# A change to a kernel

A Trainium2 kernel in raw Bass. Each change is traced through the code before it is run; then its result is given, and at the end why.

## The inputs

From the reference program:

~~~python
D_MODEL = 1024
BATCH = 1
SEQ = 1024
DEPTH = 2
BLOCK = 128
A_WIDTH = D_MODEL // 2
A_HEAD_DIM = 64
A_HEADS = A_WIDTH // A_HEAD_DIM
A_KV_HEADS = A_HEADS // 4
WINDOW = 128
B_WIDTH = D_MODEL - A_WIDTH
SSM_GROUP = 16
SSM_GROUPS = B_WIDTH // SSM_GROUP
SSM_STATE = 64
DT_MIN = 0.001
DT_MAX = 0.1
C_WIDTH = D_MODEL
C_HEADS = A_HEADS
C_HEAD_DIM = C_WIDTH // C_HEADS
C_KV_HEADS = C_HEADS // 4
IDX_HEADS = 8
IDX_DIM = 64
TOPK_MAX = 256
NUM_BUCKETS = 32
REL_MAX_DIST = 1024
EPS = 1e-6
NEG_INF = -1e30
EVEN_SPLITS = (A_WIDTH, A_KV_HEADS * A_HEAD_DIM, A_KV_HEADS * A_HEAD_DIM, A_WIDTH, B_WIDTH, B_WIDTH)
ODD_SPLITS = (C_WIDTH, C_KV_HEADS * C_HEAD_DIM, C_KV_HEADS * C_HEAD_DIM, C_WIDTH,
              IDX_HEADS * IDX_DIM, IDX_DIM, IDX_HEADS)
N_EVEN = (DEPTH + 1) // 2
N_ODD = DEPTH // 2
DEPTH_2 = 1
D_PLE = 256
D_MIX = 2 * D_MODEL
D_SSM = D_MIX // 2
D_CONF = D_MIX - D_SSM
SSM_HEAD_DIM = 64
SSM_HEADS = D_SSM // SSM_HEAD_DIM
SSM_GROUPS_2 = 2
CHUNK = 128
def setup_inputs(seed=0):
    out = dict(first_inputs(seed))
    for name, value in second_inputs(seed + 1).items():
        if name != "x":
            out[name + "_2"] = value
    return out
def setup_inputs(seed=0):
    import zlib
    import numpy as np
    out = dict(_drawn_inputs(seed))
    spreads = {}
    factors = {'norm_g': 3.657,
     'ev_q_norm_g': 8.0,
     'ev_k_norm_g': 8.0,
     'ev_sinks': 6.021,
     'ev_ssm_log_dt': 3.846,
     'ev_ssm_a_re': 8.0,
     'ev_ssm_a_im': 3.855,
     'ev_ssm_b_re': 5.034,
     'ev_ssm_b_im': 5.046,
     'ev_ssm_c_re': 5.084,
     'ev_ssm_c_im': 5.119,
     'ev_glu_b': 8.0,
     'od_q_norm_g': 8.0,
     'od_k_norm_g': 8.0}
    for name, (base, spread) in spreads.items():
        noise = np.random.default_rng([zlib.crc32(name.encode()), seed]).standard_normal(out[name].shape)
        drawn = base * np.exp(spread * noise) if base else spread * noise
        out[name] = __import__('jax').numpy.asarray(drawn.astype(out[name].dtype))
    for name, factor in factors.items():
        out[name] = (out[name] * factor).astype(out[name].dtype)
    return out
~~~

## The kernel

This version passes the check below. Parts that the changes do not touch are left out, as marked.

~~~python
import math
import numpy as np
import concourse.bass as bass
from concourse import mybir
F32 = mybir.dt.float32
BF16 = mybir.dt.bfloat16
F32R = mybir.dt.float32r
I32 = mybir.dt.int32
ALU = mybir.AluOpType
ACT = mybir.ActivationFunctionType
AX = mybir.AxisListType
T = 1024
# ... lines 13 to 22 left out
def _chunks():
# ... lines 24 to 33 left out
    se += wide("z", 4) + t("cg", 8) + wide("so", 4) + out("sc", 4)
    se += [("pp0", 2, 512), ("pp1", 2, 512)] + out("pg", 4)
# ... lines 36 to 39 left out
TWICE = ("eo", "oo", "sc", "pg")
# ... lines 41 to 78 left out
KINDS = {
    **dict.fromkeys(("xt", "on", "xs", "ys", "xe"), "turn"), **dict.fromkeys(("ln0", "ln1", "ln2"), "ln"),
    **dict.fromkeys(("h1", "h2", "h3", "h4", "res", "part"), "h"), **dict.fromkeys(("strip", "bias", "att", "neg"), "swa"),
    **dict.fromkeys(("qi", "ki", "wi", "score", "rel", "causal", "qg", "zs", "count", "bits", "pick"), "idx"),
    **dict.fromkeys(("u", "q", "v", "g", "ov", "og", "hn"), "proj"), **dict.fromkeys(("y", "ssm"), "glu"),
    **dict.fromkeys(("iota128", "iota9", "rb", "cleared", "pads"), "const"), **dict.fromkeys(("dt", "ad"), "dt"),
    **dict.fromkeys(("pp", "p", "en"), "end"),
    **{f"x{i}": f"in{i}" for i in range(8)}, **{f"y_in{i}": f"in{i}" for i in range(4)}, "gb_in0": "in4", "gb_in1": "in5", "ga_in": "in6",
    "x_again0": "in7", "x_again1": "in0", "h1_again0": "in3", "h1_again1": "in4",
    **{f"emb{i}": f"in{i}" for i in range(3)}, **{f"cv_in{i}": f"in{i}" for i in range(4)}, "res_back0": "in4", "res_back1": "in3", **{f"so_in{i}": f"in{i}" for i in range(8)},
    "p_in": "back0", "ln1_p0": "back1", "ln1_p1": "cv_out0", "ln2_p0": "out1", "ln2_p1": "out2",
    **{f"z_out{i}": f"out{i}" for i in range(6)}, **{f"u_out{i}": f"out{i}" for i in range(4)},
    **{f"y_out{i}": f"out{4 + i}" for i in range(2)}, "og_out0": "out0", "og_out1": "out4",
    "h1_out0": "out1", "h1_out1": "out2", "res_out0": "out3", "res_out1": "out2", **{f"{n}{i}": f"back{i}" for n in ("s5_U", "od_gate", "z_back") for i in range(2)},
    **{f"cg_out{i}": f"out{4 + i}" for i in range(2)},
}
class Engine:
    def __init__(self, eng):
        self.e, self.waited = eng, {}
    def wait_ge(self, sem, value):
        if sem is not None and self.waited.get(sem.name, 0) < value:
            self.e.wait_ge(sem, value)
            self.waited[sem.name] = value
class Ring:
    def __init__(self, k, name, items, after=None):
        self.k, self.name, self.items, self.n = k, name, items, 0
        self.after, self.holder = after or [None] * len(items), [None] * len(items)
# ... lines 106 to 114 left out
    def freed(self, *use):
        before = self.k.known.get(("before", self.name) + use, ("first", 0))
        if before[0] == "first":
            event = self.after[before[1]]
            return self.k.at(*event) if event else (None, 0)
        return self.k.at("free", self.name, *before)
class K:
    def __init__(self, nc, d, known):
# ... lines 123 to 126 left out
        self.pool, self.sp = Engine(nc.gpsimd), Engine(nc.sync)
# ... lines 128 to 140 left out
        self.mhalf = self.tile(o, [16]); o += 64
        self.epsc = self.tile(o, [16]); o += 64
        self.tiny = self.tile(o, [256]); o += 1024
# ... lines 144 to 151 left out
    def tile(self, off, shape, dt=F32):
# ... lines 153 to 158 left out
        return h[tuple(slice(None) for _ in range(len(shape) + 1))]
# ... lines 160 to 163 left out
    def up(self, name, *key, by=1, also=()):
        first = name if by == 16 else name.split("_")[0]
        kind = KINDS.get(first, first) if by == 16 else f"{self.mine}_{KINDS.get(first, first)}"
        n = self.count[kind] = self.count.get(kind, 0) + by
        for event in (*(((name,) + key,) if key or by == 1 or not also else ()), *also):
            assert event not in self.counted, event
            self.counted[event] = (kind, n)
        self.newest[name] = self.newest[self.mine, "any"] = (kind, n)
        return self.sem(kind), by
    def one(self, name, also=()):
        return self.up(name, "one", len(self.counted), also=also)
    def at(self, *event):
        if event not in self.known and not self.known.get("complete"):
            return None, 0
        name, n = self.known[event]
        return self.sem(name), n
    def last(self, name):
        kind, n = self.newest.get(name, (None, 0))
        return (self.sem(kind), n) if n else (None, 0)
# ... lines 183 to 205 left out
def sp_panel(k, i):
    if i is None or i >= len(PANELS):
        return
    o, kk, n = CH_OFF[PANELS[i][0]]
    src = k.d["w"][128 * o:128 * (o + kk * n)].rearrange("(p c) -> p c", p=128)
    if i >= 2:
        k.sp.wait_ge(*k.at("w_hi", i - 2))
        k.sp.wait_ge(*k.at("w_lo", i - 2))
    k.nc.sync.dma_start(k.raw[i % 2][:, 0:kk * n], src).then_inc(*k.up(f"w_raw{i % 2}", by=16, also=[("w_raw", i)]))
# ... lines 215 to 222 left out
def pool_panel(k, i):
    if i is None or i >= len(PANELS):
        return
    _, kk, n = CH_OFF[PANELS[i][0]]
    hi, lo, raw = k.hi[SLOT[i]][:, 0:kk * n], k.lo[SLOT[i]][:, 0:kk * n], k.raw[i % 2][:, 0:kk * n]
    k.pool.wait_ge(*k.at("w_hi", i))
    k.nc.gpsimd.tensor_tensor(lo, raw, hi.bitcast(F32), ALU.subtract).then_inc(*k.up("w_lo", i))
# ... lines 230 to 241 left out
def pe_half(k, name, half, out, m=128, X=None):
# ... lines 243 to 245 left out
    hs = slice(512 * half, 512 * half + 512)
    for kk in range(nk):
        ins = k.mm3(out, (wh[:, kk, 0:m], wl[:, kk, 0:m]), (xh[:, kk, hs], xl[:, kk, hs]), kk == 0, kk == nk - 1)
    return ins
def pe_rows(k, name, b, out, start=True, stop=True, X=None, k0=0):
# ... lines 251 to 253 left out
    bs = slice(128 * b, 128 * b + 128)
# ... lines 255 to 258 left out
def after(name, ahead=0):
    i = AFTER.get(PANEL_AT[name])
    return None if i is None else i + ahead
def done(name):
    return ("panel_done", PANEL_AT[name])
def pe_transposes(k, ring, name, row, ready, halves, slices=range(8)):
    for half in halves:
# ... lines 266 to 276 left out
def act_transposes(k, ring, name, scale, halves, free=(), X=None):
    for event in free:
        k.act.wait_ge(*k.at(*event))
    for half in halves:
        hi, _ = (X or halves_of(k))(half)
        for dt in range(8):
            bank = k.bank(ring[(name, half, dt)])
            sc = 1.0 if scale is None else scale[:, dt:dt + 1]
            k.act.wait_ge(*k.at(f"{name}_ps", half, dt))
            k.nc.scalar.activation(hi[:, dt, :], bank, ACT.Copy, scale=sc).then_inc(*k.up(f"{name}_hi", half, dt))
def dve_transposes(k, ring, name, scale, halves, X=None):
    for half in halves:
        hi, lo = (X or halves_of(k))(half)
        for dt in range(8):
            bank = k.bank(ring[(name, half, dt)])
            sc = 1.0 if scale is None else scale[:, dt:dt + 1]
            k.dve.wait_ge(*k.at(f"{name}_hi", half, dt))
            k.nc.vector.scalar_tensor_tensor(lo[:, dt, :], bank, sc, hi[:, dt, :].bitcast(F32), ALU.mult, ALU.subtract).then_inc(
                *k.up(f"{name}_lo", half, dt, also=[("free", ring.name, name, half, dt)]))
def pe_out(k, stage, pieces, first, mixed, turn=None, tail=2, ready=None):
    for t in range(2):
        mixed(t)
        end = len(pieces(t)) - 1
        for h in range(2):
# ... lines 301 to 316 left out
            for b in range(4 * t, 4 * t + 4):
                for i in range(whole, end + 1):
                    if ready:
                        ready(t, h, i)
                    ins = rows(i, b)
# ... lines 322 to 341 stand in the diff
        for h in range(2):
            for b in range(4 * t, 4 * t + 4):
                o = x[:, b, 512 * h:512 * h + 512]
                k.dve.wait_ge(*k.at("wide", stage, h, b))
                k.dve.wait_ge(*k.at(back, t))
                k.nc.vector.tensor_tensor(o, k.bank(4 * h + b % 4), o, ALU.add).then_inc(*k.up(event, h, b))
                if h:
# ... lines 349 to 351 left out
                    dve_ln_stats(k, x[:, b, :], b, name)
                    vector_ln_gain(k, x, b, name, *gain)
                    if t and b > 5:
                        dve_panel(k, after(f"{stage}11{b - 4}"))
                    if b % 4:
                        vector_ln_add(k, x, b - 1, name, *shift)
            if h:
                vector_ln_add(k, x, 4 * t + 3, name, *shift)
            if (t, h) == (1, 0):
                turn()
def scalar_out(k, stage, x, name, turn, begin=None):
    for t in range(2):
        for h in range(2):
            if (t, h) == (0, 1) and begin:
                begin()
            for i in range(4):
                act_panel(k, after(f"{stage}{t}{h}{i}"))
                if (t, h, i) == (1, 1, 0):
                    turn()
def pool_out(k, stage, name, begin=None):
    for t in range(2):
        for h in range(2):
            if (t, h) == (0, 1) and begin:
                begin()
# ... lines 376 to 382 stand in the diff
    mean = k.tiny[:, 24 * b + 12:24 * b + 13]
# ... lines 384 to 395 stand in the diff
        n2 = 2 * KB
        O = PH + 24 * KB
        self.QT, self.KT, self.VN = k.tile(PH, [4, 1024]), k.tile(PH + 16 * KB, [1024]), k.tile(PH + 20 * KB, [8, 128])
        self.junk = k.tile(PH, [1024])
        self.BIA = k.tile(PH + 40 * KB, [8, 256])
# ... lines 401 to 406 left out
        self.S = Ring(k, "ev_S", [3, 4, 5, 6], [("free", "ev_mis", *use) for use in (("VR", 7), ("VI", 7), ("K", 7), ("Y", 7))])
# ... lines 408 to 411 left out
        self.RQ, self.gains = k.tiny[:, 128:192], k.tiny[:, 192:193]
# ... lines 413 to 417 left out
        sc = k.tile(PH + 48 * KB, [6, 32, 9])
        self.aj, self.tj, self.em, self.mg, self.cs, self.sn = (sc[:, i, :, :] for i in range(6))
# ... lines 420 to 436 left out
        self.smr = [k.tiny[:, 64 + 16 * i:80 + 16 * i] for i in range(3)]
# ... lines 438 to 457 left out
    def sinks(self, k, p):
        return k.tiny[:, 224:232].rearrange("p (h m) -> p h m", h=2)[:, :, 2 * p:2 * p + 2]
# ... lines 460 to 463 left out
def tensor_even(k, E):
    pe, nc, at, up = k.pe, k.nc, k.at, k.up
# ... lines 466 to 519 left out
    def ssm(s):
        n, part = ssm_turn(s)
        if part == 0 and n:
            outputs(n - 1)
        if part == 0 and n < 8:
            weights(n)
        if part == 1:
# ... lines 527 to 553 left out
    for s, (kind, m, half) in enumerate(E.slots):
# ... lines 555 to 566 left out
        if s == 1:
            for i in range(4):
                bank = k.bank(E.mis.take("bias", i))
                pe.wait_ge(*E.mis.freed("bias", i))
# ... lines 571 to 573 left out
    def s1(b, p):
# ... lines 575 to 580 left out
        for i in range(2):
            for h in range(2):
                hl = slice(64 * h, 64 * h + 64)
# ... lines 584 to 596 left out
    def s3(b, p):
# ... lines 598 to 604 left out
        for c in range(nk // 128):
            for h in range(2):
                hl = slice(64 * h, 64 * h + 64)
# ... lines 608 to 610 left out
    def glu(what, m, half):
        wh, wl = pe_panel(k, f"glu{m}")
        hs, col = slice(512 * half, 512 * half + 512), 128 if what == "gate" else 0
        bank = k.bank(E.glu.take(what, m, half))
        pe.wait_ge(*E.glu.freed(what, m, half))
        for q in range(4):
            pe.wait_ge(*at("y_lo", q))
            ins = k.mm3(bank, (wh[:, q, col:col + 128], wl[:, q, col:col + 128]), (E.YH[:, q, hs], E.YL[:, q, hs]), q == 0, q == 3)
# ... lines 619 to 649 left out
    V = k.nc.vector
# ... lines 651 to 661 left out
    V = k.nc.vector
# ... lines 663 to 668 left out
def vector_even(k, E):
    dve, nc, at, up, last = k.dve, k.nc, k.at, k.up, k.last
    V = nc.vector
    def hn(b):
        dve.wait_ge(*at("hn_rs", b))
        V.tensor_scalar(k.H[:, b, :], k.H[:, b, :], k.tiny[:, 8 * b:8 * b + 1], None, ALU.mult).then_inc(*up("hn", b))
# ... lines 675 to 697 left out
    V.tensor_tensor(PIm, mg, sn, ALU.mult).then_inc(*up("s5_coef", "pow"))
    V.tensor_copy(E.R8, mg[:, :, 8]).then_inc(*one())
    V.tensor_scalar(E.TH8, E.TH, 8.0, None, ALU.mult).then_inc(*one())
    hs = U1
    dve.wait_ge(*at("s5_half"))
    V.tensor_tensor(hs, hs, hs, ALU.mult).then_inc(*one())
    V.tensor_tensor(NR, em[:, :, 1], cs[:, :, 1], ALU.mult).then_inc(*one())
    dve.wait_ge(*last("s5_coef"))
    V.scalar_tensor_tensor(NR, hs, -2.0, NR, ALU.mult, ALU.add).then_inc(*one())
# ... lines 707 to 712 left out
    V.reciprocal(DEN, DEN).then_inc(*one())
# ... lines 714 to 788 left out
    def ssm(s):
        n, part = ssm_turn(s)
# ... lines 791 to 796 left out
    def root(kind, m, half):
        if kind == "q":
            if (m, half) == (3, 1):
                dve.wait_ge(*at("qk_rt", "q"))
                V.reciprocal(E.RQ, E.RQ).then_inc(*up("qk_factors"))
            return
        dve.wait_ge(*at("qk_rt", half))
        V.reciprocal(E.rt, E.rt).then_inc(*up("qk_rec", half))
# ... lines 805 to 814 left out
    def s1(b, p):
# ... lines 816 to 820 left out
        if i == 0:
            dve.wait_ge(*at("bias", 3))
# ... lines 823 to 836 left out
    def s1b(b, p):
        Lv, sb = E.logits(E.L[(b, p)], b), E.smr[E.units.index((b, p)) % 3]
        rs, es, di = sb[:, 4:8], sb[:, 8:12], sb[:, 12:16]
        dve.wait_ge(*at("swa_exp", b, p, 4))
        V.tensor_tensor(di, rs, es, ALU.add).then_inc(*up("swa_sum", b, p, 0))
        dve.wait_ge(*last("swa_sum"))
        V.reciprocal(di, di).then_inc(*up("swa_sum", b, p, 1))
# ... lines 844 to 899 left out
def vector_odd_norm(k, E, b):
    k.dve.wait_ge(*k.at("on_rs", b))
    k.nc.vector.tensor_scalar(E.XN[b], k.H[:, b, :], k.tiny[:, 8 * b:8 * b + 1], None, ALU.mult).then_inc(*k.up("on", b))
def scalar_even(k, E):
    act, nc, at, up, last = k.act, k.nc, k.at, k.up, k.last
    A = nc.scalar
    def square(b):
        act.wait_ge(*at(f"x{b}"))
        act.wait_ge(*last("hn_sq"))
        A.activation(E.junk, k.H[:, b, :], ACT.Square, accum_out=k.tiny[:, 8 * b:8 * b + 1]).then_inc(*up("hn_sq", b))
# ... lines 910 to 927 left out
    A.activation(E.mg, E.aj, ACT.Tanh, scale=0.5).then_inc(*up("s5_exp", 1))
# ... lines 929 to 931 left out
    act.wait_ge(*at("s5_coef", "pow"))
    A.activation(E.U1, E.tj[:, :, 1], ACT.Sin, scale=0.5).then_inc(*up("s5_half"))
# ... lines 934 to 943 left out
    def tables(n):
        act.wait_ge(*at("s5_turned", n))
        A.activation(E.TC, E.TS, ACT.Sin, scale=0.5).then_inc(*up("s5_sine", n, 0))
# ... lines 947 to 950 left out
        A.activation(E.TC, E.TC, ACT.Identity, scale=-2.0, bias=1.0).then_inc(*up("s5_sine", n, 3, also=[("s5_TC", n)]))
    def weights(n):
# ... lines 953 to 958 left out
        A.activation(E.WS[:, :, 64:128], b4[:, :, 0:64], ACT.Copy, scale=-1.0).then_inc(
# ... lines 960 to 966 left out
    def ssm(s):
        n, part = ssm_turn(s)
# ... lines 969 to 973 left out
    def root(kind, m, half):
        act.wait_ge(*at("qk_ms", kind, m, half))
        if kind == "q":
            if (m, half) == (3, 1):
                A.activation(E.RQ, k.bank(E.ms)[:, 0:64], ACT.Sqrt, bias=k.epsc[:, 8:9]).then_inc(*up("qk_rt", "q"))
# ... lines 979 to 981 left out
        A.activation(E.rt, k.bank(E.mis[("ms", half)]), ACT.Sqrt, bias=k.epsc[:, 0:1], scale=1.0 / 64).then_inc(
            *up("qk_rt", half, also=[("free", "ev_mis", "ms", half)]))
    def gate(m, half):
# ... lines 985 to 990 left out
        if ("g", m, half) in E.late:
            A.activation(o, bank, ACT.Tanh, scale=0.5).then_inc(*up("g_tanh", m, half))
# ... lines 993 to 1003 left out
    for s, (kind, m, half) in enumerate(E.slots):
# ... lines 1005 to 1033 left out
        if s == 1:
            for i in range(4):
# ... lines 1036 to 1038 left out
                A.activation(E.BIA[:, 2 * i:2 * i + 2, :], k.bank(E.mis[("bias", i)]).rearrange("p (a b) -> p a b", a=2), ACT.Copy).then_inc(
                    *up("bias", i, also=[("free", "ev_mis", "bias", i)]))
        ssm(s)
    A.activation(k.tiny[:, 224:232], k.sm("sink"), ACT.Copy, scale=-1.0).then_inc(*up("neg_sink"))
# ... lines 1043 to 1047 left out
    def s1(b, p):
        i = E.units.index((b, p))
        Lv, sb = E.logits(E.L[(b, p)], b), E.smr[i % 3]
        nm, rs, es = sb[:, 0:4], sb[:, 4:8], sb[:, 8:12]
        act.wait_ge(*at("swa_max", b, p, 2))
        for m in range(4):
            A.activation(Lv[:, m], Lv[:, m], ACT.Exp, bias=nm[:, m:m + 1], accum_out=rs[:, m:m + 1]).then_inc(*up("swa_exp", b, p, m))
        A.activation(es, es, ACT.Exp).then_inc(*up("swa_exp", b, p, 4))
    def s1b(b, p):
        Lv, sb = E.logits(E.L[(b, p)], b), E.smr[E.units.index((b, p)) % 3]
        act.wait_ge(*at("swa_sum", b, p, 1))
        for m in range(3, 4):
            A.activation(Lv[:, m], Lv[:, m], ACT.Copy, scale=sb[:, 12 + m:13 + m]).then_inc(*up("swa_P", b, p, m))
# ... lines 1061 to 1092 left out
    for half in range(2):
        for m in range(4):
# ... lines 1095 to 1100 left out
            A.activation(sb, k.bank(E.glu[("gate", m, half)]), ACT.Sigmoid, bias=k.sm("glub")[:, 4 + m:5 + m]).then_inc(
# ... lines 1102 to 1121 left out
def odd_square(k, E, b):
    k.act.wait_ge(*k.at("h1", 1, b))
    k.nc.scalar.activation(E.XN[b], k.H[:, b, :], ACT.Square, accum_out=k.tiny[:, 8 * b:8 * b + 1]).then_inc(*k.up("on_sq", b))
def pool_mean_square(k, b, name, eps, n):
    c, e = k.tiny[:, 8 * b:8 * b + 1], k.tiny[:, 8 * b + 1:8 * b + 2]
    k.pool.wait_ge(*k.at(f"{name}_sq", b))
    k.nc.gpsimd.tensor_scalar(e, c, 1.0 / n, eps, ALU.mult, ALU.add).then_inc(*k.up(f"{name}_ms", b))
    k.pool.wait_ge(*k.last(f"{name}_ms"))
    k.nc.gpsimd.tensor_tensor(c, e, k.mhalf[:, 0:1], ALU.pow).then_inc(*k.up(f"{name}_rs", b))
def pool_setup(k):
    G, up = k.nc.gpsimd, k.up
# ... lines 1133 to 1151 left out
def pool_even(k, E):
    pool, nc, at, up, last = k.pool, k.nc, k.at, k.up, k.last
# ... lines 1154 to 1200 left out
    for s, (kind, m, half) in enumerate(E.slots):
# ... lines 1202 to 1205 left out
        n, part = ssm_turn(s)
# ... lines 1207 to 1222 left out
    for half in range(2):
        hs = slice(512 * half, 512 * half + 512)
        for m in range(4):
            pool.wait_ge(*at("ssm_hi", m, half))
            G.tensor_tensor(E.SL[:, m, hs], E.sgr[m], E.SH[:, m, hs].bitcast(F32), ALU.subtract).then_inc(*up("ssm_lo", m, half))
# ... lines 1228 to 1240 left out
def sync_even(k, E):
    sp, nc, at, up = k.sp, k.nc, k.at, k.up
    S, d = nc.sync, k.d
# ... lines 1244 to 1289 left out
    def gate_out(m, half):
        hs = slice(512 * half, 512 * half + 512)
        sp.wait_ge(*at("g", m, half))
        S.dma_start(d["gscr"][128 * m:128 * m + 128, hs], E.gev[m % 2][:, hs]).then_inc(
# ... lines 1294 to 1305 left out
    for s, (kind, m, half) in enumerate(E.slots):
# ... lines 1307 to 1312 left out
        n, part = ssm_turn(s)
# ... lines 1314 to 1340 left out
    for t in range(2):
        sp.wait_ge(*at("att_lo", t))
        for m in range(4):
            hs = slice(512 * t, 512 * t + 512)
            S.dma_start(E.GA[:, m, hs], d["gscr"][512 + 128 * m:640 + 128 * m, hs]).then_inc(
# ... lines 1346 to 1358 left out
def spill_h(k, t):
# ... lines 1360 to 1362 left out
    k.nc.sync.dma_start(k.d["hscr"][512 * t:512 * t + 512].rearrange("(b p) n -> p b n", p=128), k.H[:, 4 * t:4 * t + 4, :]).then_inc(
        *k.up(f"h1_out{t}", by=16, also=[("h1_out", t)]))
class Odd:
    def __init__(self, k, E):
# ... lines 1367 to 1388 left out
        at = {6: 0, 4: 1792, 3: 3072, 7: 4096, 5: 6144}
        self.JK = {b: k.tile(H0 + o, [128 * (b + 1)], BF16) for b, o in at.items()}
        self.JK[2] = k.tile(O + 7 * KB, [384], BF16)
        self.rs = k.tile(H0 + 8 * KB, [1024])
# ... lines 1393 to 1418 left out
        self.emb = [k.tile(PH + (48 + 4 * q) * KB, [1024]) for q in range(3)]
# ... lines 1420 to 1428 left out
        self.items, self.at, self.parts = items, 0, parts
# ... lines 1430 to 1434 left out
def before(unit, n, per=8):
# ... lines 1436 to 1438 left out
    pe, nc, at, up = k.pe, k.nc, k.at, k.up
# ... lines 1440 to 1559 left out
        kv, last = n // 4, 4 * Q + 3
# ... lines 1561 to 1582 left out
def vector_odd(k, O):
    dve, nc, at, up, last = k.dve, k.nc, k.at, k.up, k.last
    V = nc.vector
# ... lines 1586 to 1592 left out
    def score(b, h):
        sc, n = O.SC[b], 128 * (b + 1)
        wv = O.WI[:, b, h:h + 1]
        for c, e in O.chunks(b):
# ... lines 1597 to 1599 left out
            if h == 0:
                dve.wait_ge(*at("wi"))
                V.tensor_scalar(sc[:, c:e], rb, wv, None, ALU.mult).then_inc(*event)
            else:
                dve.wait_ge(*at("score", b, h - 1, c))
                V.scalar_tensor_tensor(sc[:, c:e], rb, wv, sc[:, c:e], ALU.mult, ALU.add).then_inc(*event)
        if h == 7:
            dve.wait_ge(*last("score"))
            dve.wait_ge(*at("causal"))
            V.tensor_tensor(sc[:, n - 128:n], sc[:, n - 128:n], O.TN, ALU.add).then_inc(*up("score", b))
# ... lines 1610 to 1705 left out
    for u in range(32):
        step(O.deal[u])
        if u == 18:
            for half in range(2):
                rs = O.rs[0:10, 512 * half:512 * half + 512]
                dve.wait_ge(*at("head_ms", half))
                V.reciprocal(rs, rs).then_inc(*up("head_rt", half))
# ... lines 1713 to 1734 left out
        V.tensor_tensor_reduce(out=p, in0=k.bank(O.pairs[b % 2], 2)[:, 0:nk], in1=win, scale=-1.0, scalar=3e38,
                               op0=ALU.add, op1=ALU.min, accum_out=sm[:, 0:1]).then_inc(*up("od_L", n, b))
    def s1b(n, Q):
        dve.wait_ge(*at("od_exp", n, 4 * Q + 3))
        V.reciprocal(O.recs[Q], O.sums[Q]).then_inc(*up("od_rec", n, Q))
# ... lines 1740 to 1773 left out
def vector_residual(k, O, half):
    k.dve.wait_ge(*k.at("emb", 2))
    for b in range(4 * half, 4 * half + 4):
        k.dve.wait_ge(*k.at("xs_ps", half, 7))
        k.dve.wait_ge(*k.at("ln0_y", b))
        k.nc.vector.scalar_tensor_tensor(k.H[:, b, :], k.H[:, b, :], ALPHA, O.emb[2], ALU.mult, ALU.add).then_inc(*k.up("res", b))
def scalar_odd(k, O):
    act, nc, at, up, last = k.act, k.nc, k.at, k.up, k.last
    A = nc.scalar
# ... lines 1783 to 1795 left out
    for half in range(2):
        hs = slice(512 * half, 512 * half + 512)
        bank = k.bank(O.proj[("ki", half)])
        act.wait_ge(*at("ki_ps", half))
        A.activation(O.KI[0:64, hs], bank[0:64], ACT.Copy).then_inc(*up("ki", half))
        A.activation(O.WIT[64:72, hs], bank[64:72], ACT.Copy, scale=8 ** -0.5).then_inc(
# ... lines 1802 to 1807 left out
    def score(b, h):
        for c, e in O.chunks(b):
# ... lines 1810 to 1812 left out
            A.activation(rb, k.bank(O.mis[("score", b, h, c)])[:, 0:e - c], ACT.Relu, scale=0.125 * 2.0 ** 90).then_inc(
# ... lines 1814 to 1817 left out
    def signs(i, b):
# ... lines 1819 to 1825 left out
        A.activation(O.JK[b], O.SC[b], ACT.Sign, bias=O.TB.bitcast(F32)[:, c:c + 1] if i else 0.0, accum_out=O.CNT[:, c:c + 1]).then_inc(*up("signs", i, b))
# ... lines 1827 to 1851 left out
    for m in range(8):
        for half in range(2):
            step(O.deal[16 + 2 * m + half])
            if (m, half) == (0, 0):
                for t in range(2):
                    act.wait_ge(*at("head_ss", 7, t))
                    A.activation(O.rs[0:10, 512 * t:512 * t + 512], k.bank(O.held[t][0])[0:10], ACT.Sqrt, bias=k.epsc[0:10, 0:1], scale=1.0 / 128).then_inc(
# ... lines 1859 to 1865 left out
    def s1(n, b):
# ... lines 1867 to 1869 left out
        A.activation(p, p, ACT.Exp, bias=sm[:, 0:1], scale=-1.0, accum_out=O.sums[b // 4][:, b % 4:b % 4 + 1]).then_inc(*up("od_exp", n, b))
# ... lines 1871 to 1894 left out
    pool, nc, at, up, last = k.pool, k.nc, k.at, k.up, k.last
# ... lines 1896 to 1924 left out
def sync_odd(k, O):
    sp, nc, at, up = k.sp, k.nc, k.at, k.up
    S, d = nc.sync, k.d
    for m in range(4):
        sp_panel(k, PANEL_AT[f"qi{m}"] + 6)
    for half in range(2):
        hs = slice(512 * half, 512 * half + 512)
        sp.wait_ge(*at("ki", half))
        S.dma_start(O.KI[64:128, hs], O.KI[0:64, hs]).then_inc(*up(f"ki_up{half}", by=16, also=[("ki_up", half)]))
# ... lines 1934 to 1971 left out
    for t in range(2):
        S.dma_start(k.H[:, 4 * t:4 * t + 4, :], d["hscr"][512 * t:512 * t + 512].rearrange("(b p) n -> p b n", p=128)).then_inc(
            *up(f"h1_again{t}", by=16, also=[("h1_again", t)]))
    for q, row in enumerate((0, 1, 6)):
        S.dma_start(O.emb[q], d["lnp"][row:row + 1, :].partition_broadcast(128)).then_inc(*up(f"emb{q}", by=16, also=[("emb", q)]))
# ... lines 1977 to 1981 left out
def spill_residual(k, half):
    for b in range(4 * half, 4 * half + 4):
        k.sp.wait_ge(*k.at("res", b))
    k.nc.sync.dma_start(k.d["hscr"][512 * half:512 * half + 512].rearrange("(b p) n -> p b n", p=128), k.H[:, 4 * half:4 * half + 4, :]).then_inc(
        *k.up(f"res_out{half}", by=16, also=[("res_out", half)]))
class Second:
    def __init__(self, k, O):
# ... lines 1989 to 2026 left out
        self.epc = k.tiny[:, 250:251]
        self.HN = k.tile(Q0, [8, 1024])
# ... lines 2029 to 2035 left out
        self.ln2 = [k.tile(H0 + 4 * j * KB, [1024]) for j in range(2)]
# ... lines 2037 to 2103 left out
def tensor_second(k, B):
    pe, nc, at, up = k.pe, k.nc, k.at, k.up
# ... lines 2106 to 2225 left out
    for h in range(2):
        for grp in range(2):
            for i in range(4):
                name = f"so{h}{i}"
                for b in range(4 * grp, 4 * grp + 4):
                    if i == 0:
                        for event in [("part", 0, b)] if h else [] if grp else free[b]:
# ... lines 2233 to 2247 left out
                if (h, grp, i) == (0, 1, 2):
                    for b in range(2):
                        pe.wait_ge(*at("part", 0, b))
# ... lines 2251 to 2255 left out
    def ready(t, h, i):
        for m in (2 * i, 2 * i + 1):
            pe.wait_ge(*at("cf_hi", m))
            pe.wait_ge(*at("cf_lo", m))
    pieces = [((B.CH, B.CL), 2 * i, 0) for i in range(4)]
    pe_out(k, "sc", lambda t: pieces, lambda t, h, b: [("h3", h, b - 4)] if t else [("part", 1, 4 * h + b)], lambda t: None,
           lambda part: pe_transposes(k, B.ex0, "xe", lambda b: B.HN[:, b, :], lambda b: [("ln1_y", b)], (0,), range(4 * part, 4 * part + 4)), 2, ready)
# ... lines 2263 to 2269 left out
    pe_transposes(k, B.ex1, "xe", lambda b: B.HN[:, b, :], lambda b: [("ln1_y", b)], (1,))
# ... lines 2271 to 2273 left out
    pe_out(k, "pg", lambda t: [(B.XF[t], 2 * i, 4 * t) for i in range(4)],
           lambda t, h, b: [("en_sig", h, b - 4)] if t else [("free", "en_x1", "xe", 1, 4 + b)] if h else [("pp", 1, b)], mixed, None, 4)
def vector_second(k, B):
    dve, nc, at, up, last = k.dve, k.nc, k.at, k.up, k.last
    V = nc.vector
# ... lines 2279 to 2301 left out
    def softplus(part):
        if part == 0:
# ... lines 2304 to 2314 left out
    for what, i, half in B.groups:
# ... lines 2316 to 2323 left out
        if half:
            dve_panel(k, after(B.panel(what, i)))
# ... lines 2326 to 2336 left out
    for h in range(2):
        for i in range(4):
            dve_panel(k, after(f"z{h}{i}"))
# ... lines 2340 to 2345 left out
    def pre(c, g):
        i = (2 * c + g) % 2
        e, hs = B.E[i], slice(8 * g, 8 * g + 8)
# ... lines 2349 to 2361 left out
        V.tensor_tensor(B.XD[i], x, bc(B.DT[:, c, hs], 2, 64), ALU.mult).then_inc(*up("sd_E0", c, g, "x", also=[("sd_E", c, g)]))
# ... lines 2363 to 2398 left out
    for m in range(1, 8):
        dve.wait_ge(*at("cv_in", m // 2))
# ... lines 2401 to 2404 left out
    def part(h, blocks):
        for b in blocks:
            st = B.st[b % 4]
            dve.wait_ge(*at("so_in", h, b))
            dve.wait_ge(*at("wide", f"so{h}", b))
            V.tensor_tensor(st, k.bank(b), st, ALU.add).then_inc(*up("part", h, b))
# ... lines 2411 to 2415 left out
    for m in range(8):
        dve.wait_ge(*at("cf_mu", 1))
        V.tensor_tensor(B.CV[:, m, :], B.CV[:, m, :], B.MU, ALU.subtract).then_inc(*up("cf_c", m))
        if m == 4:
            part(0, range(4))
# ... lines 2421 to 2423 left out
    for half in range(2):
        o = B.RS[:, 512 * half:512 * half + 512]
        dve.wait_ge(*at("cf_sd", half))
        V.reciprocal(o, o).then_inc(*up("cf_rs", half))
    dve.wait_ge(*last("cf_rs"))
    def low(m):
        dve.wait_ge(*at("cf_hi", m))
        V.tensor_tensor(B.CL[:, m, :], B.cgr[m % 4], B.CH[:, m, :].bitcast(F32), ALU.subtract).then_inc(*up("cf_lo", m))
    part(0, range(4, 8))
    for m in range(10):
# ... lines 2434 to 2442 left out
        if m == 6:
            part(1, range(4))
    part(1, range(4, 8))
    def turn():
        dve_transposes(k, B.ex0, "xe", None, (0,), lambda half: B.XF[half])
    vector_out(k, "sc", B.HN, "h3", "res_back", "ln1", [(B.ln1[j], ("ln1_p", j)) for j in range(2)], turn)
    dve_transposes(k, B.ex1, "xe", None, (1,), lambda half: B.XF[half])
    for t in range(2):
        for h in range(2):
            for b in range(4 * t, 4 * t + 4):
                o, sb = B.HN[:, b, 512 * h:512 * h + 512], B.sgr[("sig", h, b)]
                dve.wait_ge(*at("en_sig", h, b))
                dve.wait_ge(*at("pp", h, b))
                V.tensor_tensor(sb, sb, B.PP[:, b, 512 * h:512 * h + 512], ALU.mult).then_inc(*up("en_gate", h, b))
# ... lines 2457 to 2470 stand in the diff
    late = Late()
    def turned(i):
        for half in range(2):
            o = (B.XN[:, 4 * half:4 * half + 4, 128 * i:128 * i + 128] if i < 8 else
                 B.BN[:, 4 * half:4 * half + 4, 128 * (i - 8):128 * (i - 8) + 128])
# ... lines 2476 to 2481 left out
    def first(m):
# ... lines 2483 to 2487 left out
        A.activation(B.cvr[m % 2], B.u[m % 4][:, 0:1024], ACT.Identity, bias=k.sm("cfb")[:, m:m + 1], scale=k.sm("cfw", 31 * m, 31 * m + 1)).then_inc(
# ... lines 2489 to 2499 left out
    def short_first(i):
# ... lines 2501 to 2510 left out
        A.activation(B.tm[n % 2], B.xp[n % 2][:, 0:1024], ACT.Identity, bias=k.sm("cxb")[:, i:i + 1], scale=k.sm("cxw", 4 * i, 4 * i + 1)).then_inc(
# ... lines 2512 to 2516 left out
    def softplus():
# ... lines 2518 to 2520 left out
        A.activation(B.AD, B.AD, ACT.Exp, scale=-1.0).then_inc(*up("dt_ln", 1))
        act.wait_ge(*last("dt_ln"))
        A.activation(B.AD, B.AD, ACT.Ln, bias=1.0).then_inc(*up("dt_ln", 2))
        A.activation(B.an, k.sm("alog"), ACT.Exp).then_inc(*up("dt_a"))
    for what, i, half in B.groups:
        if (what, i, half) == ("gate", 0, 1):
            act_transposes(k, B.x1, "xs", None, (1,))
        hs = slice(512 * half, 512 * half + 512)
        if what == "gate":
# ... lines 2530 to 2533 left out
            A.activation(B.sg[half], k.bank(B.proj[("gate", i, half)]), ACT.Sigmoid, bias=k.sm("bglu")[:, 8 + i:9 + i]).then_inc(
# ... lines 2535 to 2548 left out
        if half:
            act_panel(k, after(B.panel(what, i)))
# ... lines 2551 to 2566 left out
    for h in range(2):
        for i in range(3):
            act_panel(k, after(f"z{h}{i}"))
# ... lines 2570 to 2577 left out
        act_panel(k, after(f"z{h}3"))
# ... lines 2579 to 2594 left out
    def cgate(m, half):
# ... lines 2596 to 2599 left out
        if half:
            act_panel(k, after(f"cg{m}"))
    def post(c, g):
# ... lines 2603 to 2608 left out
        A.activation(B.ZS[i], B.YB[i].rearrange("p a b -> p (a b)"), ACT.Square, accum_out=k.tiny[:, 240 + 2 * g:241 + 2 * g]).then_inc(*up("sd_sq", c, g))
        act.wait_ge(*at("sd_rs", c, g))
        A.activation(B.XN[:, c, 512 * g:512 * g + 512], B.YB[i].rearrange("p a b -> p (a b)"), ACT.Copy, scale=k.tiny[:, 240 + 2 * g:241 + 2 * g]).then_inc(
# ... lines 2612 to 2632 left out
    for half in range(2):
        act.wait_ge(*at("cf_sum"))
        A.activation(B.MU[:, 512 * half:512 * half + 512], k.bank(4 + half), ACT.Copy, scale=1.0 / 1024).then_inc(*up("cf_mu", half))
    for m in range(8):
# ... lines 2637 to 2640 left out
        if m >= 5:
            act_panel(k, after(f"so0{m - 5}"))
    act.wait_ge(*at("cf_eps"))
    for half in range(2):
        act.wait_ge(*at("cf_sum2"))
        A.activation(B.RS[:, 512 * half:512 * half + 512], k.bank(half), ACT.Sqrt, bias=B.epc, scale=1.0 / 1024).then_inc(*up("cf_sd", half))
    act_panel(k, after("so03"))
# ... lines 2648 to 2653 left out
    for m in range(9):
        if m < 8:
            act.wait_ge(*at("cf_n", m))
            A.activation(B.CV[:, m, :], B.CV[:, m, :], ACT.Silu, scale=k.sm("clg")[:, m:m + 1], bias=k.sm("clb")[:, m:m + 1]).then_inc(*up("cf_silu", m))
        if m:
            act.wait_ge(*at("cf_y", m - 1))
            act_parts(k, B.cgr[(m - 1) % 4], B.CH[:, m - 1, :], "cf_hi", m - 1)
        if m < 6:
            gate(m + 2)
        if m in (3, 4, 6, 7):
            act_panel(k, after(f"so1{(3, 4, 6, 7).index(m)}"))
# ... lines 2665 to 2670 left out
    scalar_out(k, "sc", B.HN, "ln1", lambda: act_transposes(k, B.ex0, "xe", None, (0,), X=lambda half: B.XF[half]), begin)
    for h in range(2):
        for b in range(8):
            act.wait_ge(*at("pp_ps", h, b))
            if (h, b) == (0, 0):
                act.wait_ge(*at("wide", "sc", 1, 7))
            A.activation(B.PP[:, b, 512 * h:512 * h + 512], k.bank(b), ACT.Copy).then_inc(*up("pp", h, b))
        act_panel(k, after(f"pp{h}"))
    act.wait_ge(*at("ln1_y", 7))
    act_transposes(k, B.ex1, "xe", None, (1,), X=lambda half: B.XF[half])
    def sig(h, b):
        act.wait_ge(*at("wide", "pg", h, b))
        sb = B.sgr.take("sig", h, b)
        act.wait_ge(*B.sgr.freed("sig", h, b))
        A.activation(sb, k.bank(4 * h + b % 4), ACT.Sigmoid).then_inc(*up("en_sig", h, b))
    for t in range(2):
        for h in range(2):
            for i in range(3):
                act_panel(k, after(f"pg{t}{h}{i}"))
# ... lines 2690 to 2695 stand in the diff
    pool.wait_ge(*at("res_out", 0))
    for u in B.u[0:3]:
        ins = G.memset(u[:, 0:30], 0.0)
    ins.then_inc(*up("pads", 0))
    pool.wait_ge(*at("res_out", 1))
# ... lines 2701 to 2708 left out
    for m in range(2):
        pool_panel(k, after(f"cg{m}"))
# ... lines 2711 to 2718 left out
    def pre(c, g):
        i, hs = (2 * c + g) % 2, slice(8 * g, 8 * g + 8)
# ... lines 2721 to 2725 left out
        G.tensor_tensor(B.YB[i], x, bc(k.sm("dk2")[:, hs], 2, 64), ALU.mult).then_inc(*up("sd_D", c, g))
# ... lines 2727 to 2731 left out
    def post(c, g):
# ... lines 2733 to 2736 left out
        ss, rs = k.tiny[:, 240 + 2 * g:241 + 2 * g], k.tiny[:, 241 + 2 * g:242 + 2 * g]
        pool.wait_ge(*at("sd_sq", c, g))
        G.tensor_scalar(rs, ss, 1.0 / 512, 1e-5, ALU.mult, ALU.add).then_inc(*up("sd_ms", c, g))
        pool.wait_ge(*last("sd_ms"))
        G.tensor_tensor(ss, rs, k.mhalf[:, 0:1], ALU.pow).then_inc(*up("sd_rs", c, g))
    ahead(0, 0)
    prev = None
    for c, g in B.units:
        pre(c, g)
        if B.cgates.get((c, g), (0, 0))[1]:
            pool_panel(k, after(f"cg{B.cgates[c, g][0]}"))
# ... lines 2748 to 2753 left out
    pool_panel(k, BACK)
    G.memset(B.epc, 1e-5).then_inc(*up("cf_eps"))
    for h in range(2):
        for i in range(4):
            pool_panel(k, after(f"so{h}{i}"))
    k.mark("se_so")
    def begin():
        for i in range(2):
            pool.wait_ge(*at("p_hi", i))
            G.tensor_tensor(B.PTL[:, i, :], B.PT[:, i, :], B.PTH[:, i, :].bitcast(F32), ALU.subtract).then_inc(*up("p_lo", i))
# ... lines 2764 to 2776 stand in the diff
    spill_residual(k, 1)
    def store(m):
        sp.wait_ge(*at("cv_tap", m, 30))
        S.dma_start(d["cvscr"][128 * m:128 * m + 128], B.cvr[m % 2]).then_inc(*up(f"cv_out{m % 2}", by=16, also=[("cv_out", m)]))
    taps = Taps(store=store)
    for what, i, half in B.groups:
        if what == "lin" and half:
            taps.put(i)
        if half and after(B.panel(what, i)):
            sp_panel(k, after(B.panel(what, i), 2))
        taps(B.taps_behind(what, i, half))
    for h in range(2):
        for i in range(3):
            sp_panel(k, after(f"z{h}{i}", 2))
# ... lines 2791 to 2795 left out
        sp_panel(k, after(f"z{h}3", 2))
    taps.room(2)
    def cgate(m, half):
        if half:
            sp_panel(k, after(f"cg{m}", 2))
# ... lines 2801 to 2818 left out
    for i in range(4):
        S.dma_start(B.CV[:, 2 * i:2 * i + 2, :], d["cvscr"][256 * i:256 * i + 256].rearrange("(m p) t -> p m t", p=128)).then_inc(
            *up(f"cv_in{i}", by=16, also=[("cv_in", i)]))
    sp_panel(k, BACK + 2)
    def part_in(n):
        if n < 16:
            h, b = n // 8, n % 8
            if n >= 4:
                sp.wait_ge(*at("so_out", n - 4))
            S.dma_start(B.st[n % 4], d["hscr"][128 * b:128 * b + 128, 512 * h:512 * h + 512]).then_inc(*up(f"so_in{4 + n % 4}", by=16, also=[("so_in", h, b)]))
    def part_out(n):
        h, b = n // 8, n % 8
        sp.wait_ge(*at("part", h, b))
        S.dma_start(d["hscr"][128 * b:128 * b + 128, 512 * h:512 * h + 512], B.st[n % 4]).then_inc(*up(f"out{n % 4}", by=16, also=[("so_out", n)]))
    def gate_in(m):
# ... lines 2834 to 2837 left out
        if m >= 4:
            sp.wait_ge(*at("cf_hi", m - 4))
            sp.wait_ge(*at("cf_lo", m - 4))
# ... lines 2841 to 2846 left out
    for n in range(4):
        part_in(n)
    gate_in(0)
    parts(0)
    for i in range(4):
        sp_panel(k, after(f"so0{i}", 2))
# ... lines 2853 to 2877 stand in the diff
    for h in range(2):
        sp_panel(k, after(f"pp{h}", 2))
    for t in range(2):
        for h in range(2):
# ... lines 2882 to 2891 stand in the diff
    P = {}
    def pan(name, w):
        kk, n = w.shape
        P[name] = w.reshape(kk // 128, 128, n).transpose(1, 0, 2).reshape(-1)
    def tiles(name, w, n):
        for i in range(n):
# ... lines 2898 to 2935 left out
    wide("sc", a["w_out_2"][0][1024:2048])
    wide("pg", a["w_ple_gate_2"][0])
# ... lines 2938 to 2994 left out
SCRATCH = {"gscr": (1024, 1024), "zscr": (1024, 1024), "cvscr": (1024, 1024), "cgscr": (1024, 1024), "strip": (8, STRIP_A + STRIP_B), "turned": (8, 128, STRIP_B), "uscr": (512, 8, 128), "yscr": (512, 8, 128), "hscr": (1024, 1024)}
# ... lines 2996 to 3000 left out
def programs(nc, d, out, known):
# ... lines 3002 to 3004 left out
    B = Second(k, O)
    k.odd, k.second, k.emb = O, B, O.emb
    for k.mine, parts in (("pe", (tensor_even, tensor_odd, tensor_second)), ("dve", (vector_even, vector_odd, vector_second)),
                          ("act", (scalar_even, scalar_odd, scalar_second)), ("pool", (pool_even, pool_odd, pool_second))):
        for part, buffers in zip(parts, (E, O, B)):
            part(k, buffers)
# ... lines 3011 to 3031 left out
~~~

## The check

Each version is built for the chip and then run in the instruction-level simulator with its race detector on. The run must end, and the outputs must be finite and agree with the reference within bounds. A version can fail by a data race, a semaphore race, a deadlock, NaN or inf, wrong values, a read of memory that it has not written, or a refusal by the build. The simulator fills memory that was never written with NaN and refuses most reads of bytes that still belong to an earlier tile. The race detector takes semaphore waits and drains, with what follows from them, as order. Queue order serves between TensorE's matmuls and transposes, except in the row-tile case below; on another engine it does not order a compute instruction's write after an earlier compute instruction's read, whatever the distance. It also counts as data races, when nothing orders them, two engines on one PSUM bank and 32-partition quadrant, reads included; two matmuls from different row tiles of one tiling mode into one bank and quadrant; and two Pool instructions in which different Q7 cores both read or both write the same 16 partitions, the cores being counted from each operand's start partition. A wait on an engine's compute instruction covers its earlier compute instructions. Most reads of SBUF or PSUM bytes last written under another tensor's name are refused, padding included.

## Change 1, to the kernel above

~~~diff
--- before.py
+++ after.py
@@ -322,20 +322,21 @@
                 ins.then_inc(*k.up("wide", stage, h, b, also=[done(n) for n in names[whole:]] if b % 4 == 3 else ()))
 def act_parts(k, src, hi, name, *key, also=()):
     k.nc.scalar.activation(hi, src, ACT.Copy).then_inc(*k.up(name, *key, also=also))
-def dve_ln_stats(k, x, b, name):
+def dve_ln_stats(k, x, b, name, halves=(0, 1)):
     o = 24 * b
     st, mv = k.tiny[:, o:o + 12], k.tiny[:, o + 12:o + 14]
-    for i in range(2):
+    for i in halves:
         k.nc.vector.bn_stats(st[:, 6 * i:6 * i + 6], x[:, 512 * i:512 * i + 512]).then_inc(*k.up(f"{name}_st", b, i))
+    if 1 not in halves:
+        return
     k.dve.wait_ge(*k.last(f"{name}_st"))
     k.nc.vector.bn_aggr(mv, st).then_inc(*k.up(f"{name}_mv", b))
-def pool_ln_scale(k, b, name, eps):
-    o = 24 * b
-    mv, rs = k.tiny[:, o + 12:o + 14], k.tiny[:, o + 14:o + 16]
-    k.pool.wait_ge(*k.at(f"{name}_mv", b))
-    k.nc.gpsimd.tensor_scalar(rs[:, 0:1], mv[:, 1:2], 1.0, eps, ALU.mult, ALU.add).then_inc(*k.up(f"{name}_rs", b, 0))
-    k.pool.wait_ge(*k.last(f"{name}_rs"))
-    k.nc.gpsimd.tensor_tensor(rs[:, 1:2], rs[:, 0:1], k.mhalf[:, 0:1], ALU.pow).then_inc(*k.up(f"{name}_rs", b, 1))
+    k.dve.wait_ge(*k.last(f"{name}_mv"))
+    k.nc.vector.tensor_scalar(k.tiny[:, o + 14:o + 15], mv[:, 1:2], 1e-5, None, ALU.add).then_inc(*k.up(f"{name}_ve", b))
+def pool_ln_scale(k, b, name):
+    rs = k.tiny[:, 24 * b + 14:24 * b + 16]
+    k.pool.wait_ge(*k.at(f"{name}_ve", b))
+    k.nc.gpsimd.tensor_tensor(rs[:, 1:2], rs[:, 0:1], k.mhalf[:, 0:1], ALU.pow).then_inc(*k.up(f"{name}_rs", b))
 def vector_out(k, stage, x, event, back, name, norm, turn, begin=None):
     gain, shift = norm
     for t in range(2):
@@ -376,7 +377,7 @@
             for i in range(4):
                 if (t, h, i) in ((1, 0, 0), (1, 1, 2)):
                     for b in range(4 * h, 4 * h + 4):
-                        pool_ln_scale(k, b, name, 1e-5)
+                        pool_ln_scale(k, b, name)
                 if (t, h) != (1, 1) or i < 2:
                     pool_panel(k, after(f"{stage}{t}{h}{i}"))
 def vector_ln_gain(k, x, b, name, gain, loaded):
@@ -384,12 +385,12 @@
     k.dve.wait_ge(*k.at(*loaded))
     k.dve.wait_ge(*k.last(f"{name}_mv"))
     k.nc.vector.scalar_tensor_tensor(x[:, b, :], x[:, b, :], mean, gain, ALU.subtract, ALU.mult).then_inc(*k.up(f"{name}_g", b))
-def vector_ln_add(k, x, b, name, shift, loaded):
+def vector_ln_add(k, x, b, name, shift, loaded, cols=slice(0, 1024), *part):
     scale = k.tiny[:, 24 * b + 15:24 * b + 16]
     k.dve.wait_ge(*k.at(*loaded))
     k.dve.wait_ge(*k.at(f"{name}_g", b))
-    k.dve.wait_ge(*k.at(f"{name}_rs", b, 1))
-    k.nc.vector.scalar_tensor_tensor(x[:, b, :], x[:, b, :], scale, shift, ALU.mult, ALU.add).then_inc(*k.up(f"{name}_y", b))
+    k.dve.wait_ge(*k.at(f"{name}_rs", b))
+    k.nc.vector.scalar_tensor_tensor(x[:, b, cols], x[:, b, cols], scale, shift[:, cols], ALU.mult, ALU.add).then_inc(*k.up(f"{name}_y", b, *part))
 class Even:
     def __init__(self, k):
         PH, X0, Hb = k.PH0, k.X0, k.H0
@@ -2457,14 +2458,22 @@
                 dve.wait_ge(*last("en_gate"))
                 dve.wait_ge(*at("xe_ps", t, 7))
                 V.scalar_tensor_tensor(o, o, ALPHA, sb, ALU.mult, ALU.add).then_inc(*up("h4", h, b, also=[("free", "en_sg", "sig", h, b)]))
+                if (t, h, b) == (1, 0, 7):
+                    dve.wait_ge(*last("h4"))
+                    dve_ln_stats(k, B.HN[:, b, :], b, "ln2", (0,))
                 if h:
                     dve.wait_ge(*last("h4"))
-                    dve_ln_stats(k, B.HN[:, b, :], b, "ln2")
+                    dve_ln_stats(k, B.HN[:, b, :], b, "ln2", (1,) if b == 7 else (0, 1))
                     vector_ln_gain(k, B.HN, b, "ln2", B.ln2[0], ("ln2_p", 0))
                     if b % 4:
                         vector_ln_add(k, B.HN, b - 1, "ln2", B.ln2[1], ("ln2_p", 1))
-            if h:
-                vector_ln_add(k, B.HN, 4 * t + 3, "ln2", B.ln2[1], ("ln2_p", 1))
+            if (t, h) == (0, 1):
+                vector_ln_add(k, B.HN, 3, "ln2", B.ln2[1], ("ln2_p", 1))
+    rs = k.tiny[:, 24 * 7 + 15:24 * 7 + 16]
+    dve.wait_ge(*at("ln2_sd"))
+    V.reciprocal(rs, rs).then_inc(*up("ln2_rs", 7))
+    for h in range(2):
+        vector_ln_add(k, B.HN, 7, "ln2", B.ln2[1], ("ln2_p", 1), slice(512 * h, 512 * h + 512), h)
 def scalar_second(k, B):
     act, nc, at, up, last = k.act, k.nc, k.at, k.up, k.last
     A = nc.scalar
@@ -2690,6 +2699,8 @@
             for b in range(4 * t, 4 * t + 4):
                 sig(h, b)
             act_panel(k, after(f"pg{t}{h}3"))
+    act.wait_ge(*at("ln2_mv", 7))
+    A.activation(k.tiny[:, 24 * 7 + 15:24 * 7 + 16], k.tiny[:, 24 * 7 + 13:24 * 7 + 14], ACT.Sqrt, bias=B.epc).then_inc(*up("ln2_sd"))
 def pool_second(k, B):
     pool, nc, at, up, last = k.pool, k.nc, k.at, k.up, k.last
     G = nc.gpsimd
@@ -2764,13 +2775,16 @@
     pool_out(k, "sc", "ln1", begin)
     for h in range(2):
         pool_panel(k, after(f"pp{h}"))
-    for t in range(2):
-        for h in range(2):
-            for i in range(4):
-                if h and i == 3:
-                    for b in range(4 * t, 4 * t + 4):
-                        pool_ln_scale(k, b, "ln2", 1e-5)
-                pool_panel(k, after(f"pg{t}{h}{i}"))
+    for h in range(2):
+        for i in range(4):
+            pool_panel(k, after(f"pg0{h}{i}"))
+    pool_ln_scale(k, 0, "ln2")
+    for i in range(3):
+        pool_ln_scale(k, 1 + i, "ln2")
+        pool_panel(k, after(f"pg10{i}"))
+    pool_panel(k, after("pg103"))
+    for b in range(4, 7):
+        pool_ln_scale(k, b, "ln2")
 def sync_second(k, B, out):
     sp, nc, at, up = k.sp, k.nc, k.at, k.up
     S, d = nc.sync, k.d
@@ -2853,25 +2867,33 @@
     parts(1)
     for m in range(1, 8):
         gate_in(m)
+    for i in range(2):
+        sp_panel(k, after(f"so1{i}", 2))
     parts(2)
-    for i in range(4):
+    for i in range(2, 4):
         sp_panel(k, after(f"so1{i}", 2))
+    def residual(t):
+        S.dma_start(B.HN[:, 4 * t:4 * t + 4, :], d["hscr"][512 * t:512 * t + 512].rearrange("(b p) n -> p b n", p=128)).then_inc(
+            *up(f"res_back{t}", by=16, also=[("res_back", t)]))
+    sp.wait_ge(*at("cf_hi", 7))
+    sp.wait_ge(*at("cf_lo", 7))
+    for n in range(8, 12):
+        sp.wait_ge(*at("so_out", n))
+    residual(0)
     parts(3)
     S.dma_start(B.PT, d["pT"].rearrange("p (k t) -> p k t", k=2)).then_inc(*up("p_in", by=16))
+    for i in range(2):
+        sp_panel(k, after(f"sc00{i}", 2))
     for j, i in enumerate((2, 3)):
         S.dma_start(B.ln1[j], d["lnp"][i:i + 1, :].partition_broadcast(128)).then_inc(*up(f"ln1_p{j}", by=16, also=[("ln1_p", j)]))
-    for m in range(8):
-        sp.wait_ge(*at("cf_hi", m))
-        sp.wait_ge(*at("cf_lo", m))
     for n in range(12, 16):
         sp.wait_ge(*at("so_out", n))
-    for t in range(2):
-        S.dma_start(B.HN[:, 4 * t:4 * t + 4, :], d["hscr"][512 * t:512 * t + 512].rearrange("(b p) n -> p b n", p=128)).then_inc(
-            *up(f"res_back{t}", by=16, also=[("res_back", t)]))
+    residual(1)
     for t in range(2):
         for h in range(2):
             for i in range(4):
-                sp_panel(k, after(f"sc{t}{h}{i}", 2))
+                if (t, h) != (0, 0) or i >= 2:
+                    sp_panel(k, after(f"sc{t}{h}{i}", 2))
     sp.wait_ge(*at("wide", "sc", 1, 7))
     for j, i in enumerate((4, 5)):
         S.dma_start(B.ln2[j], d["lnp"][i:i + 1, :].partition_broadcast(128)).then_inc(*up(f"ln2_p{j}", by=16, also=[("ln2_p", j)]))
@@ -2882,10 +2904,14 @@
             for i in range(4):
                 if after(f"pg{t}{h}{i}"):
                     sp_panel(k, after(f"pg{t}{h}{i}", 2))
-    for b in range(8):
+    for b in range(7):
         sp.wait_ge(*at("ln2_y", b))
         S.dma_start(out[128 * b:128 * b + 128, :], B.HN[:, b, :]).then_inc(*up("out", b, by=16))
-    sp.wait_ge(*at("out", 7))
+    for h in range(2):
+        hs = slice(512 * h, 512 * h + 512)
+        sp.wait_ge(*at("ln2_y", 7, h))
+        S.dma_start(out[896:1024, hs], B.HN[:, 7, hs]).then_inc(*up("out", 7, h, by=16))
+    sp.wait_ge(*at("out", 7, 1))
 def host(inp):
     a = {n: np.asarray(v) for n, v in inp.items()}
     out = {}
~~~

### Trace

1. The diff in order:
 - `dve_ln_stats` takes `halves` and adds a DVE add of 1e-5 into tiny column 24b+14 (`_ve`).
 - `pool_ln_scale` keeps only the pow, and its event becomes `(name_rs, b)`.
 - `pool_out` passes one argument fewer.
 - `vector_ln_add` takes `cols` and `*part`.
 - `vector_second` takes block 7's first-half stats early, then finishes block 7 with a reciprocal and two half adds.
 - `scalar_second` adds a Sqrt, column 181 to column 183, bias `B.epc`.
 - `pool_second` reorders the `ln2` scales and the panels.
 - `sync_second` moves panel loads, splits the residual load, issues `residual(0)` before `parts(3)`, and stores block 7 in two halves.

2. Stats. In `(0, 1)` mode the order is bn_stats, wait, bn_aggr, wait `last(_mv)`, add. Pool waits `_ve`, then runs pow from column 24b+14 to 24b+15. Could the `ln2` writes overtake `ln1` reads of these columns? This closes there.

3. Block 7. At (t,h,b) = (1,0,7) the DVE waits `last("h4")`, and bn_stats writes columns 168:174, then returns because 1 is not in `(0,)`. At (1,1,7) the half `(1,)` writes 174:180, and the wait on the newest `ln2_st` covers both. bn_aggr writes 180:182. ACT waits `ln2_mv` 7 and writes sqrt(var + 1e-5) to column 183. `B.epc` is column 250, memset under `cf_eps`, which ACT waited for earlier. The DVE waits `("ln2_sd",)`, which `up` registers without a key because by=1. The reciprocal is in place, and the two adds wait `("ln2_rs", 7)` and `ln2_g` 7. Pool now scales only 0..6, so the event is not counted twice. All operands are SBUF fp32, legal for their engines.

4. Does the Pool order deadlock? The `qi` line, `PANEL_AT + 6`, against `after(..., 2)` points to `after` being four panels on. Then `after("pg013")` is pg103, converted by ACT after sig(1,0..3), and scale 0 follows it. The DVE first needs rs 0 at b=1, after `h4(1,1)`; sig(1,3) needs at most that much even with two ring slots. The size of `sgr` is left out. Scale 2 follows panel pg110, which needs PE's t=1, h=0 pass; its banks wait `en_sig(0, *)` only, not later DVE work. Scales 4..6 follow pg113, whose ACT work needs `h4` instructions that come before rs 4 is wanted. The dropped pg11i calls point past the last panel on this distance. No cycle appears.

5. Final store. Columns 0:512 and 512:1024 of block 7 wait `ln2_y` (7,0) and (7,1). The last wait is the full total of the `out` semaphore, so every store must land. No earlier increment subset can reach that total.

6. SP panel moves. `after("so10", 2)` is sc002 and waits `w_hi` and `w_lo` of sc000. ACT converts sc000 at m=3 after `done(so10)`. Besides their own panels, PE's h=1 groups wait `("part", 0, b)` only, which precedes the DVE loop, and all gates are loaded. After `parts(3)`, sc012 waits on sc010, whose raw data came under so12. The moves close without a cycle.

7. `residual(0)`, the DRAM side. It reads `hscr` rows 0:512, meaning blocks 0..3 in both column halves: n = 0..3 and 8..11. The waits on `so_out` 8..11 are on `out0`..`out3`, cumulative over n = 0..3 too. n = 12..15 write other rows. The DRAM side is ordered. Whether `B.st` lies in the first half of HN is left out.

8. `residual(0)`, the semaphore side. `res_back0` maps through `"res_back0": "in4"`. What else counts on `in4` nearby? `part_in(n)` increments `f"so_in{4 + n % 4}"`, and `f"so_in{i}": f"in{i}"` sends n = 0, 4, 8, 12 to `in4`. So the load of st[0] for (h,b) = (1,4), n=12, shares `in4` with `res_back0`.

9. Order of the two. `part_in(12)` waits `so_out` 8, so it follows `part_out(8)`. The body of `parts` is left out, but the guard `n < 16` fits a call `part_in(n + 4)` inside the group, which places n=12 in `parts(2)`. Before the change SP waited `so_out` 12 ahead of `res_back0`. That event follows `part` (1,4), which follows the DVE's wait on `so_in` (1,4), so load 12 had landed and been consumed.

10. Does something else in the new text play that role? SP waits `cf_hi` 7, `cf_lo` 7 and `so_out` 8..11. `cf_lo` 7 is issued inside the `range(10)` loop; `part(1, range(4, 8))`, with the wait on `so_in` (1,4), comes after the loop. `so_out` 8 concerns an older buffer use. None implies that load 12 is complete.

11. Numbers. Let `in4` stand at V before load 12. The DVE waits V+16 for `so_in` (1,4). With load 12 and `res_back0` both in flight, for example 10 increments of the first and 6 of the second reach V+16. The Trainium skill's DMA page states this case: up to 16 engines add one each independently, and two DMAs in flight on one semaphore can satisfy a wait before the first has landed. SP queue order gives no completion order. If the hidden body instead issued load 12 in `parts(3)`, the same pair would be in flight with the counts swapped, and the DVE's wait for `so_in` (1,4) would be for V+32, the total of both.

12. `residual(1)` on `in3` still follows `so_out` 12..15, and the printed in3 users are older. `ln1_p0` on back1 and `ln1_p1` on cv_out0 keep their order.

13. Weighing. The arithmetic of the layer norm, the Pool order and the stores hold. The one fault is the `in4` wait that increments of two unordered DMAs can meet. It exists on every schedule as a missing order and is reached before the `sc` stage. A premature read of st[0] would be its consequence, so the detector should name the semaphore first.

Verdict before the run: it fails with a semaphore race (chance of passing: 6 in 100).

### Result

The version failed with a semaphore race.

~~~text
SemaphoreRace: SP (I-18117) increments semaphore 173:in4 from 160 to 176 and is not ordered after DVE (I-13394)'s wait for it >= 160, which can be met by SP (I-18102) (incremented it to 160) and also by this update: on hardware the wait may pass after either.
~~~

## Trying a fix

Step 8 found it and step 10 names the missing order: I-18102 is load 12 (`so_in` 1,4), taking `in4` to 160; I-18117 is `residual(0)`, taking it to 176. An SP wait on `so_in` (1,4) before the latter orders it after the counted increments.

~~~diff
--- before.py
+++ after.py
@@ -2880,4 +2880,5 @@
     for n in range(8, 12):
         sp.wait_ge(*at("so_out", n))
+    sp.wait_ge(*at("so_in", 1, 4))
     residual(0)
     parts(3)
~~~

SP now waits for `in4` at 160 before adding the 16 that reach 176, so the DVE's wait for 160 counts only landed loads. The load waited on is already issued and its wait on `so_out` 8 already met, so no cycle arises. `residual(1)` keeps older `in3` users. The main risk is a hidden data race: the placement of `B.st` and the other buffers against the first half of `HN` is not printed. Chance of passing: 84 in 100.

The patched version passed the check.

The run confirms that SP's wait on `so_in` (1,4) leaves no fault that the check finds; the patched version was not run on a chip. It cures the fault and gives up the overlap of `residual(0)` with load 12, while the early load stays ahead of `parts(3)`. That load 12 is "already issued" rests on the left-out body of `parts`. Mapping `res_back0` in `KINDS` to a semaphore that no `so_in` load uses would also part the two counts; the other users of that semaphore would need the same check.

## Why change 1 failed

For a wait for at least a count on a semaphore that only DMAs raise, an increment that it did not count is safe only when ordered after that wait or after the increments that it counted. With two DMAs on one semaphore it matters because each adds its 16 in increments that land independently, so a part of each can fill the count. Before the change, `so_out` 12 supplied the order.

A chip could be harmed: the Trainium skill's page "DMA: Bandwidth & Descriptors" reports stale reads on trn2. Here `st[0]` could be added before its load had landed.

The trace in hindsight. The forecast was right. Steps 8 to 11 decided it: shared `in4`, the lost `so_out` 12 wait, and the mixed count, with V = 144. Step 9 guessed that load 12 stands in `parts(2)`, since the body of `parts` is left out; the message's order, 160 and then 176, supports it. Step 4 inferred the distance of `after` and left the size of `sgr` open, and step 7 left the place of `B.st` open. The patched version keeps all those lines and adds one wait, so the simulator found no fault there.

To carry over. When a DMA is moved ahead of waits, list every transfer that shares its completion semaphore and check that each earlier one's waiter, if its wait does not count the moved DMA's increment, or the full count that it waits for, is still ordered before the new issue; data and buffer order alone do not show it.
